# A change to a kernel

A Trainium2 kernel in raw Bass. Each change is traced through the code before it is run; then its result is given, and at the end why.

## The inputs

From the reference program:

~~~python
D_MODEL = 1024
BATCH = 1
SEQ = 1024
DEPTH = 1
N_META = 16
GLA_WIDTH = D_MODEL // 2
GLA_HEADS = 4
GLA_DV = GLA_WIDTH // GLA_HEADS
GLA_DK = GLA_DV // 2
GLA_QK = GLA_HEADS * GLA_DK
GATE_RANK = 16
GATE_NORM = 16.0
CHUNK = 64
SUB = 16
CONV_CH = D_MODEL - GLA_WIDTH
CONV_K = 3
D_FF = 4 * D_MODEL
EPS = 1e-6
PROJ_SIZES = (GLA_QK, GLA_QK, GLA_WIDTH, GLA_WIDTH, GATE_RANK, CONV_CH, CONV_CH, CONV_CH)
PROJ_WIDTH = 2 * GLA_QK + 2 * GLA_WIDTH + GATE_RANK + 3 * CONV_CH
_first_inputs = first_inputs
_narrow_inputs = first_inputs
HEAD_DIM = 64
W_FOX = (D_MODEL * 3 // 8) // HEAD_DIM * HEAD_DIM
N_HEADS_FOX = W_FOX // HEAD_DIM
CONV_CH_2 = D_MODEL // 4
W_DIL = D_MODEL - W_FOX - CONV_CH_2
N_HEADS_DIL = W_DIL // HEAD_DIM
DILATION_PAIRS = ((128, 1), (512, 4), (2048, 16))
CONV_K_2 = 31
FFN_CONV_K = 3
D_FF_2 = ((8 * D_MODEL // 3 + 127) // 128) * 128
Q_BLOCK = 128
OFF_QA = 0
OFF_KA = OFF_QA + W_FOX
OFF_VA = OFF_KA + W_FOX
OFF_FA = OFF_VA + W_FOX
def setup_inputs(seed=0):
    out = dict(first_inputs(seed))
    for name, value in second_inputs(seed + 1).items():
        if name != "x":
            out[name + "_2"] = value
    for name, value in third_inputs(seed + 2).items():
        if name != "x":
            out[name + "_3"] = value
    return out
def setup_inputs(seed=0):
    import zlib
    import numpy as np
    out = dict(_drawn_inputs(seed))
    spreads = {}
    factors = {'norm1_pre_3': 3.638, 'norm1_post_3': 3.91, 'b_pool_3': 3.636}
    for name, (base, spread) in spreads.items():
        noise = np.random.default_rng([zlib.crc32(name.encode()), seed]).standard_normal(out[name].shape)
        drawn = base * np.exp(spread * noise) if base else spread * noise
        out[name] = jnp.asarray(drawn.astype(out[name].dtype))
    for name, factor in factors.items():
        out[name] = (out[name] * factor).astype(out[name].dtype)
    return out
~~~

## The kernel

This version passes the check below. Parts that the changes do not touch are left out, as marked.

~~~python
from contextlib import ExitStack
import numpy as np
import concourse.bass as bass
from concourse import mybir
F = mybir.dt.float32
R = mybir.dt.float32r
BF = mybir.dt.bfloat16
U8 = mybir.dt.uint8
ALU = mybir.AluOpType
ACT = mybir.ActivationFunctionType
AX = mybir.AxisListType
MUL, ADD, SUB, MAX, MIN = ALU.mult, ALU.add, ALU.subtract, ALU.max, ALU.min
P = 128
S = 1024
NMETA = 16
EPS = 1e-6
# ... lines 17 to 23 stand in the diff
COLS = {}
def _columns():
    at = 0
    for name, n in (("norm_mix", 8), ("norm_mlp", 8), ("norm_final", 8), ("b_gate", 2), ("gla_norm", 1),
# ... lines 28 to 35 left out
class Count:
    def __init__(self, sem, step=1):
        self.sem, self.step, self.n, self.at = sem, step, 0, {}
    def inc(self, *names):
        self.n += self.step
        for name in names:
            assert self.at.get(name, self.n) == self.n, name
            self.at[name] = self.n
        return self.sem, self.step
    def __call__(self, name):
        return self.sem, self.at[name]
    def now(self):
        return self.sem, self.n
# ... lines 49 to 51 left out
    def wait_ge(self, sem, value):
        if value > self.passed.get(sem.name, 0):
            self.passed[sem.name] = value
            self.e.wait_ge(sem, value)
# ... lines 56 to 66 left out
def half(hf):
    return slice(512 * hf, 512 * hf + 512)
def blk(c):
    return slice(P * c, P * c + P)
def stream(d):
# ... lines 72 to 74 left out
    def mlp(up, dn, name_up, name_dn, sizes, pairs=False, aux=(), aux_at=()):
        first = [sum(sizes[:g]) for g in range(len(sizes))]
        done = [0]
# ... lines 78 to 140 left out
    w, lo = (2 * LEVELS[li], LEVELS[li]) if li < 7 else (2, li - 7)
    return ap.rearrange("p (n w) -> p n w", w=w)[:, :, lo:lo + max(1, w // 2)]
DUN = [(br, t_, u) for br in range(3) for t_ in range(3) for u in range(8)]
DSEQ = []
# ... lines 145 to 148 left out
FUN = [(t_, qd) for t_ in range(3) for qd in (1, 0)]
# ... lines 150 to 169 left out
SIZES2 = [2] + [4] * 5
FIRST2 = [sum(SIZES2[:g]) for g in range(6)]
def build(nc, d, out):
    ctx = ExitStack()
    with ctx:
        def sem(name):
            return ctx.enter_context(nc.semaphore(name))
        base = -(-nc.sbuf_base // 64) * 64
        XO, HO = base, base + 32768
        GO = HO + 65536
        WO = GO + 65536
        RO = WO + 24576
        TO = RO + 4096
        CO = TO + 12288
        def at(name, off, shape, dt=F):
            return nc.alloc_sbuf_tensor_at(name, list(shape), dt, offset=off)
# ... lines 186 to 194 left out
        X = at("X", XO, [P, 8, S])
        HH, HL = at("HH", HO, [P, 8, S], R), at("HL", HO + 32768, [P, 8, S], R)
        GH, GL = at("GH", GO, [P, 8, S], R), at("GL", GO + 32768, [P, 8, S], R)
        raw = [at(f"raw{i}", WO + 4096 * i, [P, 1024]) for i in range(4)]
        wlo = [at(f"wlo{i}", WO + 4096 * i, [P, 1024], R) for i in range(4)]
        whi = [at(f"whi{i}", WO + 16384 + 4096 * i, [P, 1024], R) for i in range(2)]
        RT = at("RT", RO, [P, S])
        T = [at(f"T{i}", TO + 4096 * i, [P, S]) for i in range(3)]
        ps = [ctx.enter_context(nc.psum_tensor(f"ps{i}", [P, 1024], F)) for i in range(3)]
        misc = ctx.enter_context(nc.psum_tensor("ps3", [P, 1024], F))
        ident = const("ident", [P, P])
        ones = const("ones", [P, P])
        identb = const("identb", [P, P], BF)
        DG2 = const("DG2", [P, NMETA])
        rms = const("rms", [P, 40])
# ... lines 210 to 221 left out
        epsc = const("epsc", [P, 1])
        rx = const("rx", [P, 8])
        pbias, lz, gains = (at("pbias", meta_at, [P, 48]), at("lz", meta_at + 192, [P, 16]),
                            at("gains", meta_at + 256, [P, 32]))
# ... lines 226 to 260 left out
        FM, SRD = at("FM", HO + 15 * 4096 + 3456, [P, 2, 4, 2]), at("SRD", HO + 15 * 4096 + 3520, [P, 8])
        SRF = at("SRF", HO + 15 * 4096 + 3552, [P, 8])
# ... lines 263 to 284 left out
        MIX = unit("MIX", GO, 8, [P, 8, S])
# ... lines 286 to 294 left out
        XR = unit("XR", HO, 0, [P, 8, S])
        ysc = nc.dram_tensor("ysc", (P, 8, S), F, kind="Internal").ap()
        sgsc = nc.dram_tensor("sgsc", (P, 4, S), F, kind="Internal").ap()
        xsc = nc.dram_tensor("xsc", (P, 8, S), F, kind="Internal").ap()
        vsc = nc.dram_tensor("vsc", (S, 384), F, kind="Internal").ap()
        msc = nc.dram_tensor("msc", (S, 36), F, kind="Internal").ap()
        wl = stream(d)
# ... lines 302 to 310 stand in the diff
        def raw_of(name):
            n = int(np.prod(wl[widx[name]][1].shape[1:]))
            return raw[widx[name] % 4][:, 0:n]
        metas = ["gr", "k0", "k1"] + [f"v{m}" for m in range(4)] + [f"{n}{m}" for m in range(4) for n in ("cc", "cx")]
# ... lines 315 to 323 left out
        slot = {}
# ... lines 325 to 362 left out
        def either(name):
            return po(name) if name in po.at else dv(name)
        def before_scores(k, i_):
            if (k, i_) == (0, 7):
                return dv("dm71")
            lo = 4 * FUN[k][1]
# ... lines 369 to 371 left out
        def side_read(x):
# ... lines 373 to 376 left out
            if x[0] == "rd sum":
                return ac("rd sd")
            if x[0] == "rf sum":
# ... lines 380 to 386 stand in the diff
            q.wait_ge(*dv("consts"))
            held = [None] * 3
            turn = [0]
            one, two = rms[:, 8:16], rms[:, 32:40]
            def take(g):
                n = turn[0] % 3
                turn[0] += 1
                if held[n]:
                    q.wait_ge(*freed(held[n]))
                held[n], slot[g] = g, n
                return ps[n]
            def weights(name, nk, m=P):
                return (whi_of(name).rearrange("p (k m) -> p k m", k=nk), wlo_of(name).rearrange("p (k m) -> p k m", k=nk))
            def begin(name, hi, lo, toks, nk, k0=0, m=P, ks=None, between=None):
                whi_, wlo_ = weights(name, nk, m)
                o_ = take(name)
                q.wait_ge(*po("lo " + name))
                ks = ks or list(range(nk))
                if name in metas:
                    meta_rows(name, whi_, wlo_, m)
                def step(n):
# ... lines 408 to 416 left out
                    for tok in toks(k0 + k):
                        q.wait_ge(*tok)
                    first, last = k == ks[0], k == ks[-1]
# ... lines 420 to 425 left out
                        i.then_inc(*pe.inc(name))
                return step
            def job(name, hi, lo, toks, nk, **more):
# ... lines 429 to 434 stand in the diff
                    if n < 8:
                        first(n)
                    if n == lag:
                        second = begin(b, hi, lo, toks, 8)
                    if second:
                        second(n - lag)
            def meta_rows(name, whi_, wlo_, m):
                n = metas.index(name)
                q.wait_ge(*(ac("meta sd") if name == "gr" else dv("zm1") if name == "v0" else ac(metas[n - 1] + " mt")))
# ... lines 444 to 462 left out
            def sums(n, last, lastb=None):
                q.wait_ge(*last)
                for b in range(8):
                    i = e.matmul(misc[:, 512 + b:513 + b], T[2][:, blk(b)], ones[:, 0:1], start=(b == 0), stop=True, skip_group_check=True)
                i.then_inc(*pe.inc(n + " ss"))
                if lastb:
                    q.wait_ge(*lastb)
                    for b in range(8):
                        i = e.matmul(misc[:, 520 + b:521 + b], T[1][:, blk(b)], ones[:, 0:1], start=False, stop=True, skip_group_check=True)
                    i.then_inc(*pe.inc(n + " ssb"))
            def spread(g, r, tok):
                o_ = take(g)
                q.wait_ge(*tok)
                for b in range(8):
                    i = e.transpose(o_[:, blk(b)], r[:, b:b + 1].broadcast_to([P, P]), ident[:])
                i.then_inc(*pe.inc(g))
            def spread_misc(g, r, *tok):
                for t in tok:
                    q.wait_ge(*t)
                for b in range(8):
                    i = e.transpose(misc[:, blk(b)], r[:, b:b + 1].broadcast_to([P, P]), ident[:])
                i.then_inc(*pe.inc(g))
            def turn8(g, src, *tok):
                o_ = take(g)
# ... lines 487 to 491 left out
            hhs, hls = [HH[:, k, :] for k in range(8)], [HL[:, k, :] for k in range(8)]
            ghs, gls = [GH[:, k, :] for k in range(8)], [GL[:, k, :] for k in range(8)]
# ... lines 494 to 497 left out
            def h1(k):
# ... lines 499 to 505 left out
            for m in range(2):
                o_ = take(f"z{m}")
# ... lines 508 to 518 left out
            def fills(name):
                for x in FILL.get(name, ()):
# ... lines 521 to 535 left out
                    elif x[0] == "meta":
                        o_ = take("kdm")
# ... lines 538 to 543 left out
                    elif x[0] == "kv":
                        o_ = take(f"kv{a}")
# ... lines 546 to 557 left out
                    elif x[0] == "front":
                        o_ = take(f"o{a}")
# ... lines 560 to 571 left out
                    elif x[0] == "back":
                        o_ = take(f"oT{a}")
# ... lines 574 to 597 left out
            def row(f):
                e.matmul(misc[:, f:f + 1], adat[:, f % 2, :], ones[:, 0:1], start=True, stop=True).then_inc(*pe.inc(f"row{f}"))
            def row_step(n):
                for f in rows:
                    if f == 0:
                        q.wait_ge(*ac("cx3 mt"))
                    q.wait_ge(*dv(f"red ada{f}"))
                    row(f)
# ... lines 606 to 636 stand in the diff
            mlp("up", "dn", [4] * 8, lambda k: [dv(f"hl2 {k}")], "n2", dv("n2 acc7"), step=row_step)
            row_step(-1)
            def h3(k):
# ... lines 640 to 687 left out
            def side_by(x):
                i = DSEQ.index(x)
                if i > 1:
                    what, m = DSEQ[i - 2]
# ... lines 692 to 854 left out
            for n, (what, g, j) in enumerate(mlp_plan("fup", "fdn", SIZES2)):
# ... lines 856 to 864 left out
                else:
                    s_ = 4 * (g % 2)
# ... lines 867 to 881 left out
            def pool_out(m):
                o_ = take(f"yb{m}")
# ... lines 884 to 894 left out
            def spatial(m):
                o_ = take(f"sp{m}")
# ... lines 897 to 900 left out
                i.then_inc(*pe.inc(f"sp{m}"))
            for m in range(4):
                job(f"zu{m}", hhs, hls, h5, 8)
                if m == 0:
                    pool_out(3)
                elif m == 1:
# ... lines 907 to 922 stand in the diff
            q.wait_ge(*dv("consts"))
            todo = list(cut)
            def highs(upto):
# ... lines 926 to 933 stand in the diff
            def square(n, k, x, *tok, g=None):
                for t in tok:
                    q.wait_ge(*t)
                if k == 0:
                    e.activation(T[2][:], x, ACT.Square).then_inc(*ac.inc(f"{n} sq0"))
                else:
                    if g is None:
                        if k > 2:
                            q.wait_ge(*either(f"{n} acc{k - 2}"))
                    elif k > 1:
                        q.wait_ge(*either(f"{n} acc{k - 1}"))
                    b = T[(k - 1) % 2] if g is None else T[0]
                    e.activation(b[:], x, ACT.Square).then_inc(*ac.inc(f"{n} sq{k}"))
# ... lines 947 to 953 left out
            def root(n, width, double=False):
                q.wait_ge(*pe(n + (" ssb" if double else " ss")))
                e.activation(rms[:, 0:8], misc[:, 512:520], ACT.Sqrt, scale=1.0 / width, bias=epsc[:]).then_inc(*ac.inc(n + " sd"))
                if double:
                    q.wait_ge(*dv(n + " s2"))
                    e.activation(rms[:, 16:24], rms[:, 16:24], ACT.Sqrt, scale=1.0 / width, bias=epsc[:]).then_inc(*ac.inc(n + " sd2"))
# ... lines 960 to 987 left out
            def high(n, x, dst, *tok, scale=1.0):
                for t in tok:
                    q.wait_ge(*t)
                e.activation(dst, x, ACT.Copy, scale=scale).then_inc(*ac.inc(n))
# ... lines 992 to 1030 left out
            def fills(name, only=None):
                for x in FILL.get(name, ()):
# ... lines 1033 to 1047 left out
                    elif x[0] == "front":
                        o_ = ps[slot[f"o{a}"]]
# ... lines 1050 to 1078 left out
            for m in range(4):
# ... lines 1080 to 1090 left out
                e.activation(T[(8 + m) % 3][:], U[:, 2:], ACT.Copy, scale=col("conv1", 3 * m + 2)).then_inc(*ac.inc(f"c1 {m}"))
# ... lines 1092 to 1098 left out
            for m in range(8):
                behind(f"wo{m}")
                if m:
                    high(f"hh2 {m - 1}", X[:, m - 1, :], HH[:, m - 1, :], dv(f"x2 {m - 1}"), dv("yl7"), pe("cb3"), scale=col("norm_mlp", m - 1))
# ... lines 1103 to 1109 stand in the diff
                    if bias:
                        e.activation(t[:], t[:], ACT.Relu, bias=bias(f)).then_inc(*ac.inc(f"{up}r{f}"))
                    q.wait_ge(*dv(f"{up}s{f}"))
                    sl = 4 * (f // 4 % 2) + f % 4
                    if f >= 8:
                        q.wait_ge(*pe(f"{dn}{f // 4 - 2}_7"))
# ... lines 1116 to 1118 left out
                    e.activation(GH[:, sl, :], t[:], ACT.Copy).then_inc(*ac.inc(f"{up}hi{f}"))
                for what, g, j in mlp_plan(up, dn, sizes):
                    if what == "up":
                        f = 4 * g + j
# ... lines 1123 to 1135 stand in the diff
                        if after:
                            after(f"{dn}{g}_{j}")
                        if g == 0 and first_copy:
                            q.wait_ge(*pe(f"{dn}0_{j}"))
# ... lines 1140 to 1148 stand in the diff
                    highs(i + 2)
            def on_last3(m):
                high(f"hh3 {m}", X[:, m, :], HH[:, m, :], dv(f"dn x7 {m}"), *([pe("up31")] if m == 0 else []), scale=gprod[:, m:m + 1])
# ... lines 1152 to 1297 left out
            for m in range(8):
                behind(f"w2o{m}")
                if m == 0:
                    q.wait_ge(*pe("rx sp"))
                    q.wait_ge(*pe("fT31 1"))
                    e.activation(RT[:], ps[slot["rx sp"]][:], ACT.Copy).then_inc(*ac.inc("rx rt", "free rx sp"))
# ... lines 1304 to 1308 left out
            def conv(f, dst):
                q.wait_ge(*dv(f"ct{f}"))
                e.activation(dst[:], T[CT[f][0]][:], ACT.Identity, scale=col("ffn_w", 3 * f + 2), bias=col("ffn_b", f)).then_inc(*ac.inc(f"ct{f}"))
            def gate2(m):
                a_ = T[CT[m][1]]
                conv(m, a_)
                q.wait_ge(*dv(f"cv{m}b"))
                e.activation(a_[:], a_[:], ACT.Silu).then_inc(*ac.inc(f"sl{m}"))
# ... lines 1317 to 1322 stand in the diff
                e.activation(GH[:, 4 * (g % 2) + j, :], T[CT[m][1]][:], ACT.Copy).then_inc(*ac.inc(f"fuphi{m}"))
            def on_last5(m):
                high(f"hh5 {m}", X[:, m, :], HH[:, m, :], dv(f"fdn x5 {m}"), *([pe("fupb21")] if m == 0 else []), scale=gprod[:, 8 + m:9 + m])
# ... lines 1326 to 1329 left out
            q.wait_ge(*dv("gains"))
# ... lines 1331 to 1373 left out
            for m in range(4):
# ... lines 1375 to 1380 left out
                e.activation(ZB[m][0][:], ZB[m][0][:], ACT.Identity, bias=pbias[:, 8 + m:9 + m]).then_inc(*ac.inc(f"zb{m}"))
                if m == 0:
                    q.wait_ge(*dv("bna"))
                    e.activation(RV[:], MV[:, :, 1], ACT.Sqrt, bias=epsc[:]).then_inc(*ac.inc("rv"))
            for m in range(4):
                behind(f"zu{m}")
                if m == 0:
                    yb(3)
                gelu(f"zu{m}", UU[:, m, :], pbias[:, m:m + 1])
            for k in range(4, 8):
# ... lines 1391 to 1418 stand in the diff
                e.tensor_tensor(o, a, b, op).then_inc(*dv.inc(*names))
            def stt(o, a, s_, b, op0, op1, *names):
                e.scalar_tensor_tensor(out=o, in0=a, scalar=s_, in1=b, op0=op0, op1=op1).then_inc(*dv.inc(*names))
            def copy(o, a, *names):
                e.tensor_copy(o, a).then_inc(*dv.inc(*names))
            def by_rt(g, dst, *names):
                q.wait_ge(*pe(g))
                e.tensor_tensor(dst, ps[slot[g]][:], RT[:], MUL).then_inc(*dv.inc("free " + g, *names))
            def low(n, x, g, hi, dst):
                q.wait_ge(*ac(n.replace("hl", "hh")))
                e.scalar_tensor_tensor(out=dst, in0=x, scalar=g, in1=hi.bitcast(F), op0=MUL, op1=SUB).then_inc(*dv.inc(n))
            def square_sum(n, k, g=None):
                if k == 0:
                    return
                b = T[(k - 1) % 2] if g is None else T[0]
                q.wait_ge(*ac(f"{n} sq{k}"))
                if k > 1:
                    q.wait_ge(*either(f"{n} acc{k - 1}"))
                e.tensor_tensor(T[2][:], T[2][:], b[:], ADD).then_inc(*dv.inc(f"{n} acc{k}"))
            def factors(n, double=False):
                s1, r1, s2_, r2, r12 = (rms[:, 8 * i:8 * i + 8] for i in range(5))
# ... lines 1440 to 1613 left out
            def to_x(name, m, *names):
                q.wait_ge(*pe(name))
                tt(X[:, m, :], ps[slot[name]][:], X[:, m, :], ADD, "free " + name, *names)
# ... lines 1617 to 1619 left out
            for m in range(8):
                q.wait_ge(*dma[f"x{m}"]("load2"))
# ... lines 1622 to 1627 left out
            def row_sum(name, f, *tok):
                q.wait_ge(*po(name))
                for t in tok:
                    q.wait_ge(*t)
                e.tensor_reduce(adat[:, f % 2, :], raw_of(name).rearrange("p (k m) -> p m k", k=8), AX.X, ADD).then_inc(*dv.inc("red " + name))
            def row_step(n):
# ... lines 1634 to 1640 stand in the diff
                    if f > 2:
                        q.wait_ge(*po(f"{up}lo{f - 3}"))
                    if bias:
                        tt(t[:], ps[slot[f"{up}{f}"]][:], RT[:], MUL, f"{up}t{f}", f"free {up}{f}")
                        q.wait_ge(*ac(f"{up}r{f}"))
                    else:
                        stt(t[:], ps[slot[f"{up}{f}"]][:], 0.0, RT[:], MAX, MUL, f"{up}t{f}", f"free {up}{f}")
                        q.wait_ge(*dv.now())
                    tt(t[:], t[:], t[:], MUL, f"{up}s{f}")
                n = 0
                for what, g, j in mlp_plan(up, dn, sizes):
                    if step:
                        step(n)
# ... lines 1654 to 1676 stand in the diff
                weigh("hl3", m, gprod[:, m:m + 1])
                square_sum("n3", m, g=True)
            mlp("up", "dn", [4] * 8, "n2", "dn x", on_last3, step=row_step)
# ... lines 1680 to 1684 left out
            for k in range(8):
                q.wait_ge(*dma[f"x{k}"]("spill1"))
            q.wait_ge(*ac("n3 rt"))
# ... lines 1688 to 1938 left out
            for m in range(4):
# ... lines 1940 to 1952 left out
                for j in range(m + 1):
                    s_ = 1 << j
                    o_ = (a_, b_)[j % 2]
# ... lines 1956 to 1981 left out
            def spatial(m):
                t = T[m % 3]
                q.wait_ge(*pe(f"sp{m}"))
# ... lines 1985 to 1995 left out
            for k in (4, 6):
                q.wait_ge(*ac(f"y3h{k}"))
                tt(HL[:, k, :], YB[:, k - 4, :], HH[:, k, :].bitcast(F), SUB, f"y3l{k}")
# ... lines 1999 to 2043 stand in the diff
            q.wait_ge(*dv("consts"))
            todo = list(cut)
            def lows(upto):
                while todo and widx[todo[0]] <= upto:
                    name = todo.pop(0)
                    q.wait_ge(*ac("hi " + name))
                    e.tensor_tensor(wlo_of(name), raw_of(name), whi_of(name).bitcast(F), SUB).then_inc(*po.inc("lo " + name))
            def behind(name):
                lows(widx[name] + 2)
            def tt(o, a, b, op, *names):
                e.tensor_tensor(o, a, b, op).then_inc(*po.inc(*names))
            def square_sum(n, k):
                q.wait_ge(*ac(f"{n} sq{k}"))
                if k > 1:
                    q.wait_ge(*either(f"{n} acc{k - 1}"))
                tt(T[2][:], T[2][:], T[(k - 1) % 2][:], ADD, f"{n} acc{k}")
# ... lines 2060 to 2064 left out
            def low(n, x, hi, dst, tok):
                q.wait_ge(*tok)
                tt(dst, x, hi.bitcast(F), SUB, n)
# ... lines 2068 to 2105 left out
            def mlp(up, dn, sizes, step=None, on_last=None, late=1):
# ... lines 2107 to 2163 left out
            for n, (what, g, j) in enumerate(mlp_plan("fup", "fdn", SIZES2)):
                if what == "up":
                    m = FIRST2[g] + j
                    behind(f"fupa{m}")
# ... lines 2168 to 2173 stand in the diff
                    row2_step(n, f"fdn{g}_{j}")
                    if g == 5 and j:
                        square_sum_b("n5", j - 1)
# ... lines 2177 to 2193 left out
            for k in (5, 7):
                low(f"y3l{k}", YB[:, k - 4, :], HH[:, k, :], HL[:, k, :], ac(f"y3h{k}"))
            for k in (1, 3):
# ... lines 2197 to 2212 stand in the diff
            def load(sem_name, o, i, name):
                e.dma_start(o, i).then_inc(*dma[sem_name].inc(name))
            def loads(upto):
                while w_todo and w_todo[0] <= upto:
                    j = w_todo.pop(0)
                    name, ap, sp_ = wl[j]
                    if j >= 4:
                        n0, _, sp0 = wl[j - 4]
# ... lines 2221 to 2225 left out
            def behind(name):
                loads(widx[name] + 4)
# ... lines 2228 to 2353 left out
            for k in range(8):
                q.wait_ge(*at_x6(k))
                load(f"x{k}", xsc[:, k, :], X[:, k, :], "spill2")
            for what, g, j in mlp_plan("fa1_", "fa2_", [4] * 8):
                behind(f"fa1_{4 * g + j}" if what == "up" else f"fa2_{g}_{j}")
                if what == "dn" and g == 7 and j == 1:
                    q.wait_ge(*pe("fa1_31"))
# ... lines 2361 to 2370 stand in the diff
        done = [c.at for c in (pe, ac, dv, po)], {n: c.at for n, c in dma.items()}
        (pe, ac, dv, po), dma = counts(Count)
        for c, a in zip((pe, ac, dv, po), done[0]):
# ... lines 2374 to 2378 left out
        def _(e):
            sync(e)
        @block.scalar
        def _(e):
            scalar(e)
        @block.vector
        def _(e):
            vector(e)
        @block.gpsimd
        def _(e):
            gpsimd(e)
        @block.tensor
        def _(e):
# ... lines 2392 to 2497 left out
~~~

## The check

Each version is built for the chip and then run in the instruction-level simulator with its race detector on. The run must end, and the outputs must be finite and agree with the reference within bounds. A version can fail by a data race, a semaphore race, a deadlock, NaN or inf, wrong values, a read of memory that it has not written, or a refusal by the build. The simulator fills memory that was never written with NaN and refuses most reads of bytes that still belong to an earlier tile.

## Change 1, to the kernel above

~~~diff
--- before.py
+++ after.py
@@ -17,7 +17,8 @@
 FF2 = 2816
 NPAIR = FF2 // 128
 ADA_AT = sorted([0, 1, 2] + [n for n in range(4, 88) if (n - 4) % 12 in (0, 1, 2, 5, 7, 9)] + [15, 27, 39])
-ROW_AT = [n for n in range(3, 62) if n % 4]
+ROW_AT = [n for n in range(2, 62) if n < 5 or n == 13 or 14 <= n < 53 and (n - 14) % 12 < 3
+          or n >= 18 and (n - 18) % 12 in range(1, 8)]
 LEVELS = (64, 32, 16, 8, 4, 2, 1)
 NEG = -1e30
 W2 = 6
@@ -302,9 +303,12 @@
         widx = {name: i for i, (name, ap, sp_) in enumerate(wl)}
         cut = [name for name, ap, sp_ in wl if sp_]
         cidx = {name: i for i, name in enumerate(cut)}
+        ring = [name for name in cut if name != "fa1_1"]
+        ridx = {name: i for i, name in enumerate(ring)}
+        WX = at("WX", GO + 4 * 4096, [P, 1024], R)
         def whi_of(name):
             n = int(np.prod(wl[widx[name]][1].shape[1:]))
-            return whi[cidx[name] % 2][:, 0:n]
+            return (WX if name == "fa1_1" else whi[ridx[name] % 2])[:, 0:n]
         def wlo_of(name):
             n = int(np.prod(wl[widx[name]][1].shape[1:]))
             return wlo[widx[name] % 4][:, 0:n]
@@ -380,7 +384,7 @@
                 return ac(f"rf sd{x[1]}")
             return dv(f"{x[0]} {x[1]} 2")
         def at_x6(k):
-            return po(f"x6 {k}") if k else dv(f"x6 {k}")
+            return po(f"x6 {k} 1")
         def tensor(e):
             q = Waits(e)
             q.wait_ge(*dma["const"]("ident"))
@@ -429,6 +433,36 @@
                 step = begin(name, hi, lo, toks, nk, **more)
                 for n in range(nk):
                     step(n)
+            def halves(names, hi, lo, toks, nk, k0=0, between=None, along=False):
+                parts = []
+                for hf in range(2):
+                    order = [(n, k) for k in range(nk) for n in range(len(names))] if along else [(n, k) for n in range(len(names)) for k in range(nk)]
+                    for n, k in order:
+                        if n == len(parts):
+                            parts.append((take(names[n]),) + weights(names[n], nk))
+                            q.wait_ge(*po("lo " + names[n]))
+                        o_, whi_, wlo_ = parts[n]
+                        if between:
+                            between(names[n], hf, k)
+                        for tok in toks(k0 + k, hf):
+                            q.wait_ge(*tok)
+                        e.matmul(o_[:, half(hf)], whi_[:, k, :], hi[k0 + k][:, half(hf)], start=k == 0, stop=False)
+                        e.matmul(o_[:, half(hf)], whi_[:, k, :], lo[k0 + k][:, half(hf)], start=False, stop=False)
+                        i = e.matmul(o_[:, half(hf)], wlo_[:, k, :], hi[k0 + k][:, half(hf)], start=False, stop=k == nk - 1)
+                        if k == nk - 1:
+                            i.then_inc(*pe.inc(names[n] if hf else names[n] + " h0"))
+            def sums_half(n, hf, at_, *tok):
+                for t in tok:
+                    q.wait_ge(*t)
+                for b in range(4):
+                    i = e.matmul(misc[:, at_ + b:at_ + b + 1], T[2][:, blk(4 * hf + b)], ones[:, 0:1], start=(b == 0), stop=True, skip_group_check=True)
+                i.then_inc(*pe.inc(f"{n} ss{hf}"))
+            def spread_half(n, hf, o_, *tok):
+                for t in tok:
+                    q.wait_ge(*t)
+                for b in range(4 * hf, 4 * hf + 4):
+                    i = e.transpose(o_[:, blk(b)], rms[:, 8 + b:9 + b].broadcast_to([P, P]), ident[:])
+                i.then_inc(*pe.inc(f"{n} sp{hf}"))
             def joined(a, b, lag, hi, lo, toks, **more):
                 first, second = begin(a, hi, lo, toks, 8, **more), None
                 for n in range(8 + lag):
@@ -606,31 +640,25 @@
                 rows.clear()
                 if n in ADA_AT:
                     rows.append(ADA_AT.index(n))
-            def mlp(up, dn, sizes, htok, norm, nlast, step=None, joint=False):
-                def norm_in(k):
-                    if k == 2:
-                        sums(norm, nlast)
-                    elif k == 5:
-                        spread_misc(norm + " sp", one, dv(norm + " r1"))
+            def mlp(up, dn, sizes, htok, norm=None, nlast=None, step=None):
                 n = 0
                 for what, g, j in mlp_plan(up, dn, sizes):
-                    if what == "up" and joint and g == 0 and j < 3:
-                        if j == 0:
-                            joined(f"{up}0", f"{up}1", 3, hhs, hls, htok)
-                        elif j == 2:
-                            job(f"{up}2", hhs, hls, htok, 8, between=norm_in)
-                    elif what == "up":
+                    if what == "up":
                         f = 4 * g + j
-                        job(f"{up}{f}", hhs, hls, htok, 8)
+                        if norm or f > 2:
+                            job(f"{up}{f}", hhs, hls, htok, 8)
                         if step:
                             step(n)
-                        if f == 0:
+                        if norm and f == 0:
                             sums(norm, nlast)
-                        if f == 1:
+                        if norm and f == 1:
                             spread(norm + " sp", one, dv(norm + " r1"))
-                    else:
+                    elif norm or (g, j) != (len(sizes) - 1, 7):
                         s_ = 4 * (g % 2)
-                        job(f"{dn}{g}_{j}", ghs, gls, lambda k: [po(f"{up}lo{4 * g + k - s_}")], sizes[g], k0=s_)
+                        if norm or (g, j) != (len(sizes) - 1, 6):
+                            job(f"{dn}{g}_{j}", ghs, gls, lambda k: [po(f"{up}lo{4 * g + k - s_}")], sizes[g], k0=s_)
+                        else:
+                            halves([f"{dn}{g}_6", f"{dn}{g}_7"], ghs, gls, lambda k, hf: [po(f"{up}lo{4 * g + k - s_}")], sizes[g], k0=s_, between=tail)
                         if step:
                             step(n)
                     n += 1
@@ -907,16 +935,36 @@
                     spatial(0)
                 if m:
                     spatial(m)
-            for m in range(8):
-                job(f"wo3{m}", hhs, hls, lambda k: [dv(f"y3l{k}") if k % 2 == 0 else po(f"y3l{k}")], 8,
-                    ks=[4, 5, 6, 7, 0, 1, 2, 3])
+            y3 = [dv(f"y3l{k}") if k % 2 == 0 else po(f"y3l{k}") for k in range(8)]
+            for m in range(6):
+                job(f"wo3{m}", hhs, hls, lambda k: [y3[k]], 8, ks=[4, 5, 6, 7, 0, 1, 2, 3])
                 if m == 0:
                     spread("n5 one", one, dv("n5 r12"))
-            sums("nm", dv("nm acc7"))
-            spread("nm sp", one, dv("nm r1"))
-            mlp("fa1_", "fa2_", [4] * 8, lambda k: [dv(f"hl6 {k}")], "nx", dv("nx acc7"), joint=True)
-            sums("nf", dv("nf acc7"))
-            spread("nf sp", one, dv("nf r1"))
+            def mix_norm(name, hf, k):
+                if (name, hf, k) == ("wo36", 1, 4):
+                    sums_half("nm", 0, 512, dv("nm acc7 h0"))
+                elif (name, hf, k) == ("wo37", 1, 1):
+                    spread_half("nm", 0, misc, dv("nm r1 h0"))
+            halves(["wo36", "wo37"], hhs, hls, lambda k, hf: [y3[k]], 8, between=mix_norm)
+            def next_norm(name, hf, k):
+                if (name, hf, k) == ("fa1_0", 0, 3):
+                    sums_half("nm", 1, 512, dv("nm acc7 h1"), ac("nm sd h0"))
+                elif (name, hf, k) == ("fa1_0", 0, 7):
+                    spread_half("nm", 1, misc, dv("nm r1 h1"))
+                elif (name, hf, k) == ("fa1_0", 1, 4):
+                    sums_half("nx", 0, 0, dv("nx acc7 h0"), dv("mixn 7 0"))
+            halves(["fa1_0", "fa1_1", "fa1_2"], hhs, hls, lambda k, hf: [dv(f"hl6 {k} {hf}")], 8, between=next_norm, along=True)
+            sums_half("nx", 1, 512, dv("nx acc7 h1"), dv("mixn 7 1"))
+            spread_half("nx", 0, misc, dv("nx r1 h0"))
+            spread_half("nx", 1, misc, dv("nx r1 h1"))
+            def tail(name, hf, k):
+                if (name, hf, k) == ("fa2_7_7", 1, 1):
+                    sums_half("nf", 0, 512, dv("nf acc7 h0"))
+                elif (name, hf, k) == ("fa2_7_7", 1, 3):
+                    spread_half("nf", 0, misc, dv("nf r1 h0"))
+            mlp("fa1_", "fa2_", [4] * 8, lambda k: [])
+            sums_half("nf", 1, 512, dv("nf acc7 h1"), ac("nf sd h0"))
+            spread_half("nf", 1, misc, dv("nf r1 h1"))
         def scalar(e):
             q = Waits(e)
             q.wait_ge(*dma["const"]("ident"))
@@ -926,8 +974,10 @@
                 while todo and widx[todo[0]] <= upto:
                     name = todo.pop(0)
                     q.wait_ge(*dma[f"w{widx[name] % 4}"](name))
-                    if cidx[name] >= 2:
-                        q.wait_ge(*pe(cut[cidx[name] - 2]))
+                    if name == "fa1_1":
+                        q.wait_ge(*pe("wo30"))
+                    elif ridx[name] >= 2:
+                        q.wait_ge(*pe(ring[ridx[name] - 2]))
                     e.activation(whi_of(name), raw_of(name), ACT.Copy).then_inc(*ac.inc("hi " + name))
             def behind(name):
                 highs(widx[name] + 2)
@@ -1103,7 +1153,7 @@
                     square("n2", m - 1, X[:, m - 1, :])
             high("hh2 7", X[:, 7, :], HH[:, 7, :], dv("x2 7"), scale=col("norm_mlp", 7))
             square("n2", 7, X[:, 7, :])
-            def mlp(up, dn, sizes, norm, pre, bias=None, first_copy=None, after=None, on_last=None, rt_free=(), late=1):
+            def mlp(up, dn, sizes, norm, pre, bias=None, first_copy=None, after=None, on_last=None, rt_free=()):
                 def drain(f):
                     t = T[f % 3]
                     q.wait_ge(*dv(f"{up}t{f}"))
@@ -1123,13 +1173,16 @@
                         behind(f"{up}{f}")
                         if after:
                             after(f"{up}{f}")
-                        if f == late - 1:
+                        if f == 0 and norm:
                             root(norm, 1024)
-                        elif f == late:
+                        elif f == 1 and norm:
                             to_rt(norm, *rt_free)
-                            for n in range(f + 1):
+                            drain(0)
+                            drain(1)
+                        elif f == 2 and not norm:
+                            for n in range(3):
                                 drain(n)
-                        elif f > late:
+                        elif f > 1:
                             drain(f)
                     else:
                         behind(f"{dn}{g}_{j}")
@@ -1140,9 +1193,10 @@
                             for t_ in first_copy[1](j):
                                 q.wait_ge(*t_)
                             e.activation(X[:, j, :], ps[slot[f"{dn}0_{j}"]][:], ACT.Copy).then_inc(*ac.inc(f"{first_copy[0]} {j}", f"free {dn}0_{j}"))
-                        if g == len(sizes) - 1 and j:
+                        if g == len(sizes) - 1 and j and (norm or j < 7):
                             on_last(j - 1)
-                on_last(7)
+                if norm:
+                    on_last(7)
             def after_row(name):
                 i = widx[name] + 1
                 if i < len(wl) and not wl[i][2]:
@@ -1317,6 +1371,9 @@
             def hidden2(g, j):
                 m = FIRST2[g] + j
                 conv(NPAIR + m, T[CT[NPAIR + m][1]])
+                if g and j == SIZES2[g] - 1:
+                    for j_ in range(3 if g == 1 else 1):
+                        behind(f"fdn{g - 1}_{j_}")
                 q.wait_ge(*dv(f"fups{m}"))
                 if g > 1 and j == 0:
                     q.wait_ge(*pe(f"fdn{g - 2}_7"))
@@ -1391,28 +1448,69 @@
                 high(f"y3h{k}", YB[:, k - 4, :], HH[:, k, :], ac(f"yb{k - 4}"), pe("zu3"))
             for k in range(4):
                 high(f"y3h{k}", UU[:, k, :], HH[:, k, :], dv(f"uu{k}"))
-            for m in range(8):
+            def mixed(m, hf=None):
+                h = slice(0, S) if hf is None else half(hf)
+                tag = "" if hf is None else f" h{hf}"
+                o_ = ps[slot[f"wo3{m}"]][:, h]
+                q.wait_ge(*pe(f"wo3{m} h0" if hf == 0 else f"wo3{m}"))
+                if m > 2 and hf != 1:
+                    q.wait_ge(*dv(f"nm acc{m - 2}" if m < 7 else "nm acc5"))
+                t = T[(m - 1) % 2] if m else T[2]
+                e.activation(t[:, h], o_, ACT.Square).then_inc(*ac.inc(f"nm sq{m}{tag}"))
+                e.activation(MIX[:, m, h], o_, ACT.Copy, scale=gains[:, 8 + m:9 + m]).then_inc(*ac.inc(f"mix{m}{tag}", *([] if hf == 0 else [f"free wo3{m}"])))
+            def root_half(n, hf, at_):
+                q.wait_ge(*pe(f"{n} ss{hf}"))
+                e.activation(rms[:, 4 * hf:4 * hf + 4], misc[:, at_:at_ + 4], ACT.Sqrt, scale=1.0 / 1024, bias=epsc[:]).then_inc(*ac.inc(f"{n} sd h{hf}"))
+            for m in range(6):
                 behind(f"wo3{m}")
-                q.wait_ge(*pe(f"wo3{m}"))
                 if m == 0:
                     q.wait_ge(*dv("y3l2"))
                     q.wait_ge(*po("y3l3"))
-                square("nm", m, ps[slot[f"wo3{m}"]][:], *([dv("uu3")] if m == 0 else []))
-                e.activation(MIX[:, m, :], ps[slot[f"wo3{m}"]][:], ACT.Copy, scale=gains[:, 8 + m:9 + m]).then_inc(*ac.inc(f"mix{m}", f"free wo3{m}"))
-            root("nm", 1024)
+                    q.wait_ge(*dv("uu3"))
+                mixed(m)
+            mixed(6, 0)
+            mixed(7, 0)
+            root_half("nm", 0, 512)
+            mixed(6, 1)
+            behind("wo36")
+            highs(widx["fa1_1"])
             done = 0
-            for k in range(8):
-                high(f"hh6 {k}", X[:, k, :], HH[:, k, :], at_x6(k), pe("wo37"), scale=gains[:, 16 + k:17 + k])
-                if k in (0, 1, 2, 4, 6):
-                    square("nx", done, X[:, done, :], *([pe("nm sp")] if k == 0 else []))
-                    done += 1
-            for k in range(done, 8):
-                square("nx", k, X[:, k, :])
+            for hf in range(2):
+                h = half(hf)
+                for k in range(8):
+                    high(f"hh6 {k} {hf}", X[:, k, h], HH[:, k, h], po(f"x6 {k} {hf}"), pe("wo37"), scale=gains[:, 16 + k:17 + k])
+                    if (k, hf) == (1, 0):
+                        mixed(7, 1)
+                        highs(widx["fa1_2"])
+                    elif (k, hf) == (5, 0):
+                        root_half("nm", 1, 512)
+                    elif (k, hf) == (7, 1):
+                        root_half("nx", 0, 0)
+                    t = T[(k - 1) % 2] if k else T[2]
+                    if k == 0:
+                        q.wait_ge(*pe(f"nm ss{hf}"))
+                    elif k > 2:
+                        q.wait_ge(*either(f"nx acc{k - 2} h{hf}"))
+                    else:
+                        q.wait_ge(*dv(f"nm acc7 h{hf}"))
+                    e.activation(t[:, h], X[:, k, h], ACT.Square).then_inc(*ac.inc(f"nx sq{k} h{hf}"))
+            root_half("nx", 1, 512)
+            for hf in range(2):
+                q.wait_ge(*pe(f"nx sp{hf}"))
+                e.activation(RT[:, half(hf)], misc[:, half(hf)], ACT.Copy).then_inc(*ac.inc("nx rt" if hf else "nx rt0"))
             def on_last7(m):
                 square("nf", m, X[:, m, :], dv(f"fa2_ x7 {m}"), *([po("fa1_lo31")] if m == 0 else []))
-            mlp("fa1_", "fa2_", [4] * 8, "nx", [pe("wo37"), at_x6(7)], bias=lambda f: pbias[:, 12 + f:13 + f],
-                late=2, first_copy=("fa2_ x0", lambda j: [dma[f"x{j}"]("spill2"), dv("nx acc7")]), on_last=on_last7, rt_free=[dv("uu3")])
-            root("nf", 1024)
+                e.activation(X[:, m, :], X[:, m, :], ACT.Copy, scale=gains[:, 24 + m:25 + m]).then_inc(*ac.inc(f"xg {m}"))
+            mlp("fa1_", "fa2_", [4] * 8, None, [pe("wo37"), at_x6(7)], bias=lambda f: pbias[:, 12 + f:13 + f],
+                first_copy=("fa2_ x0", lambda j: [dma[f"x{j}"]("spill2"), dv("nx acc7 h1")]), on_last=on_last7)
+            for hf in range(2):
+                h = half(hf)
+                for m in (6, 7):
+                    q.wait_ge(*dv(f"fa2_ x7 {m} h{hf}"))
+                    q.wait_ge(*dv("nf acc4" if m == 6 else "nf acc5"))
+                    e.activation(T[(m - 1) % 2][:, h], X[:, m, h], ACT.Square).then_inc(*ac.inc(f"nf sq{m} h{hf}"))
+                    e.activation(X[:, m, h], X[:, m, h], ACT.Copy, scale=gains[:, 24 + m:25 + m]).then_inc(*ac.inc(f"xg {m} h{hf}"))
+                root_half("nf", hf, 512)
         def vector(e):
             q = Waits(e)
             def tt(o, a, b, op, *names):
@@ -1634,7 +1732,7 @@
                 if n in ADA_AT:
                     f = ADA_AT.index(n)
                     row_sum(f"ada{f}", f, *([pe(f"row{f - 2}")] if f > 1 else []))
-            def mlp(up, dn, sizes, norm, x_name, on_last, bias=False, step=None, first=None, late=1):
+            def mlp(up, dn, sizes, norm, x_name, on_last, bias=False, step=None, first=None):
                 def drain(f):
                     t = T[f % 3]
                     q.wait_ge(*pe(f"{up}{f}"))
@@ -1654,23 +1752,29 @@
                     n += 1
                     if what == "up":
                         f = 4 * g + j
-                        if f == late - 1:
+                        if f == 0 and norm:
                             factors(norm)
-                        elif f == late:
+                        elif f == 1 and norm:
                             q.wait_ge(*ac(norm + " rt"))
-                            for m in range(f + 1):
+                            drain(0)
+                            drain(1)
+                        elif f == 2 and not norm:
+                            q.wait_ge(*ac("nx rt"))
+                            for m in range(3):
                                 drain(m)
-                        elif f > late:
+                        elif f > 1:
                             drain(f)
                     elif g or not first:
                         if g > 1 or g and not first:
                             q.wait_ge(*dv(f"{x_name}{g - 1} {j}"))
                         elif g:
                             q.wait_ge(*first(j))
-                        to_x(f"{dn}{g}_{j}", j, f"{x_name}{g} {j}")
-                        if g == len(sizes) - 1 and j:
+                        if norm or g < len(sizes) - 1 or j < 6:
+                            to_x(f"{dn}{g}_{j}", j, f"{x_name}{g} {j}")
+                        if g == len(sizes) - 1 and j and (norm or j < 7):
                             on_last(j - 1)
-                on_last(7)
+                if norm:
+                    on_last(7)
             def on_last3(m):
                 if m == 0:
                     q.wait_ge(*pe("up31"))
@@ -1999,45 +2103,70 @@
             for k in (0, 2):
                 q.wait_ge(*ac(f"y3h{k}"))
                 tt(HL[:, k, :], UU[:, k, :], HH[:, k, :].bitcast(F), SUB, f"y3l{k}")
-            for m in range(8):
+            def add_half(n, k, hf):
+                h = half(hf)
+                q.wait_ge(*ac(f"{n} sq{k} h{hf}"))
+                if k > 1:
+                    q.wait_ge(*(dv(f"{n} acc5") if k == 6 and n != "nx" else either(f"{n} acc{k - 1} h{hf}")))
+                tt(T[2][:, h], T[2][:, h], T[(k - 1) % 2][:, h], ADD, f"{n} acc{k} h{hf}")
+            def factors_half(n, hf):
+                q.wait_ge(*ac(f"{n} sd h{hf}"))
+                e.reciprocal(rms[:, 8 + 4 * hf:12 + 4 * hf], rms[:, 4 * hf:4 * hf + 4]).then_inc(*dv.inc(f"{n} r1 h{hf}"))
+            for m in range(6):
                 square_sum("nm", m)
                 if m == 0:
                     q.wait_ge(*pe("n5 one"))
                     for k in range(8):
                         q.wait_ge(*ac(f"n5 sqb7"))
                         stt(X[:, k, :], X[:, k, :], col("g_final", k), ps[slot["n5 one"]][:], MUL, MUL, f"x5n {k}", *(("free n5 one",) if k == 7 else ()))
-            factors("nm")
-            q.wait_ge(*pe("nm sp"))
-            def x_ready(k):
-                q.wait_ge(*at_x6(k))
-                low(f"hl6 {k}", X[:, k, :], gains[:, 16 + k:17 + k], HH[:, k, :], HL[:, k, :])
-            for k in range(8):
-                q.wait_ge(*ac(f"mix{k}"))
-                tt(MIX[:, k, :], MIX[:, k, :], ps[slot["nm sp"]][:], MUL, f"mixn {k}", *(("free nm sp",) if k == 7 else ()))
-                if k == 0:
-                    q.wait_ge(*dv.now())
-                    tt(X[:, k, :], X[:, k, :], MIX[:, k, :], ADD, f"x6 {k}")
-                elif k == 2:
-                    x_ready(0)
-                elif k > 2:
-                    x_ready(k - 2)
-            x_ready(6)
-            x_ready(7)
-            for k in range(3, 8):
-                square_sum("nx", k)
+            add_half("nm", 6, 0)
+            add_half("nm", 7, 0)
+            factors_half("nm", 0)
+            add_half("nm", 6, 1)
+            for hf in range(2):
+                h = half(hf)
+                q.wait_ge(*pe(f"nm sp{hf}"))
+                for n in range(11):
+                    if n < 8:
+                        q.wait_ge(*ac(f"mix{n}" if n < 6 else f"mix{n} h{hf}"))
+                        tt(MIX[:, n, h], MIX[:, n, h], misc[:, h], MUL, f"mixn {n} {hf}")
+                    if 2 <= n < 10:
+                        k = n - 2
+                        q.wait_ge(*ac(f"hh6 {k} {hf}"))
+                        stt(HL[:, k, h], X[:, k, h], gains[:, 16 + k:17 + k], HH[:, k, h].bitcast(F), MUL, SUB, f"hl6 {k} {hf}")
+                    if n > 3 and n % 2 == 0:
+                        add_half("nx", n - 3, hf)
+                    if (n, hf) == (3, 0):
+                        add_half("nm", 7, 1)
+                    elif (n, hf) == (7, 0):
+                        factors_half("nm", 1)
+            factors_half("nx", 0)
+            factors_half("nx", 1)
             def on_last7(m):
                 square_sum("nf", m)
             def first_copy_x(j):
                 return ac(f"fa2_ x0 {j}")
-            mlp("fa1_", "fa2_", [4] * 8, "nx", "fa2_ x", on_last7, bias=True, first=first_copy_x, late=2)
-            factors("nf")
-            q.wait_ge(*pe("nf sp"))
-            for k in range(8):
-                stt(X[:, k, :], X[:, k, :], gains[:, 24 + k:25 + k], ps[slot["nf sp"]][:], MUL, MUL, f"xo {k}", *(("free nf sp",) if k == 7 else ()))
-                if k % 2:
-                    q.wait_ge(*dma[f"xr{k}"](f"xr{k}"))
-                    q.wait_ge(*dv.now())
-                    tt(XR[:, k, :], XR[:, k, :], X[:, k, :], ADD, f"out {k}")
+            mlp("fa1_", "fa2_", [4] * 8, None, "fa2_ x", on_last7, bias=True, first=first_copy_x)
+            for hf in range(2):
+                h = half(hf)
+                for m in (6, 7):
+                    name = f"fa2_7_{m}"
+                    q.wait_ge(*pe(name if hf else name + " h0"))
+                    q.wait_ge(*dv(f"fa2_ x6 {m}"))
+                    tt(X[:, m, h], ps[slot[name]][:, h], X[:, m, h], ADD, f"fa2_ x7 {m} h{hf}")
+                for m in (6, 7):
+                    add_half("nf", m, hf)
+                factors_half("nf", hf)
+            for hf in range(2):
+                h = half(hf)
+                q.wait_ge(*pe(f"nf sp{hf}"))
+                for k in range(8):
+                    q.wait_ge(*ac(f"xg {k}" if k < 6 else f"xg {k} h{hf}"))
+                    tt(X[:, k, h], X[:, k, h], misc[:, h], MUL, f"xo {k} {hf}")
+                    if k in (2, 5, 7):
+                        q.wait_ge(*dma[f"xr{k}"](f"xr{k}"))
+                        q.wait_ge(*dv.now())
+                        tt(XR[:, k, h], XR[:, k, h], X[:, k, h], ADD, f"out {k} {hf}")
         def gpsimd(e):
             q = Waits(e)
             q.wait_ge(*dma["const"]("ident"))
@@ -2168,6 +2297,9 @@
                     behind(f"fupb{m}")
                     row2_step(n, f"fupb{m}")
                     sl = 4 * (g % 2) + j
+                    if g and j == SIZES2[g] - 1:
+                        for j_ in range(3 if g == 1 else 1):
+                            behind(f"fdn{g - 1}_{j_}")
                     low(f"fuplo{m}", T[CT[m][1]][:], GH[:, sl, :], GL[:, sl, :], ac(f"fuphi{m}"))
                 else:
                     behind(f"fdn{g}_{j}")
@@ -2197,16 +2329,25 @@
                 low(f"y3l{k}", UU[:, k, :], HH[:, k, :], HL[:, k, :], ac(f"y3h{k}"))
             for m in range(8):
                 behind(f"wo3{m}")
-            for k in range(1, 8):
-                q.wait_ge(*dv(f"mixn {k}"))
-                tt(X[:, k, :], X[:, k, :], MIX[:, k, :], ADD, f"x6 {k}")
-                if k in (3, 5):
-                    square_sum("nx", k // 2)
+            lows(widx["fa1_2"])
+            for hf in range(2):
+                h = half(hf)
+                for n in range(10):
+                    if n < 8:
+                        q.wait_ge(*dv(f"mixn {n} {hf}"))
+                        tt(X[:, n, h], X[:, n, h], MIX[:, n, h], ADD, f"x6 {n} {hf}")
+                    k = n - 2
+                    if k > 0 and k % 2 == 0 and k < 8:
+                        q.wait_ge(*ac(f"nx sq{k} h{hf}"))
+                        q.wait_ge(*dv(f"nx acc{k - 1} h{hf}"))
+                        tt(T[2][:, h], T[2][:, h], T[(k - 1) % 2][:, h], ADD, f"nx acc{k} h{hf}")
             mlp("fa1_", "fa2_", [4] * 8, late=2)
-            for k in range(0, 8, 2):
-                q.wait_ge(*dv(f"xo {k}"))
-                q.wait_ge(*dma[f"xr{k}"](f"xr{k}"))
-                tt(XR[:, k, :], XR[:, k, :], X[:, k, :], ADD, f"out {k}")
+            for hf in range(2):
+                h = half(hf)
+                for k in (0, 1, 3, 4, 6):
+                    q.wait_ge(*dv(f"xo {k} {hf}"))
+                    q.wait_ge(*dma[f"xr{k}"](f"xr{k}"))
+                    tt(XR[:, k, h], XR[:, k, h], X[:, k, h], ADD, f"out {k} {hf}")
         def sync(e):
             q = Waits(e)
             w_todo = list(range(len(wl)))
@@ -2361,10 +2502,11 @@
                     for k in range(8):
                         q.wait_ge(*dma[f"x{k}"]("spill2"))
                         load(f"xr{k}", XR[:, k, :], xsc[:, k, :], f"xr{k}")
-            for k in range(8):
-                q.wait_ge(*(dv(f"out {k}") if k % 2 else po(f"out {k}")))
-                load("out", out[:, k, :], XR[:, k, :], f"out {k}")
-            q.wait_ge(*dma["out"]("out 7"))
+            for hf in range(2):
+                for k in range(8):
+                    q.wait_ge(*(dv if k in (2, 5, 7) else po)(f"out {k} {hf}"))
+                    load("out", out[:, k, half(hf)], XR[:, k, half(hf)], f"out {k} {hf}")
+            q.wait_ge(*dma["out"]("out 7 1"))
         (pe, ac, dv, po), dma = counts(Draft)
         for fn in (tensor, scalar, vector, gpsimd, sync):
             fn(Tally())
~~~

### Trace

1. Hunks, in the diff's order.
 - `ROW_AT`: which mlp steps run ada rows (adat, misc bank 0).
 - `ring`, `ridx`, `WX`: `fa1_1` leaves the two-slot `whi` ring and takes GO+16384, which is `GH[:, 4]`.
 - `at_x6`: now `po("x6 k 1")`.
 - Tensor helpers `halves`, `sums_half`, `spread_half`: half-wide products in `ps`, sums and spreads in `misc`.
 - Tensor `mlp`: the `norm=None` form skips ups 0 to 2 and splits `fa2_7_6`/`fa2_7_7`.
 - Tensor tail: wo36/wo37 and fa1_0..2 in halves, with the nm, nx and nf norms per half.
 - Scalar `highs`: ring waits by `ridx`; `fa1_1` waits `pe("wo30")`.
 - Scalar `mlp`, `hidden2`: late drains; extra `behind` calls for fdn.
 - Scalar tail: `mixed`, `root_half`, `hh6 k hf`, `nx sq`, `nx rt`, `xg`.
 - Vector `mlp` and tail: `add_half`, `factors_half`, `mixn n hf`, `hl6 k hf`, `xo`, `out`.
 - GpSimd: fdn `behind` calls; `lows(widx["fa1_2"])`; `x6 n hf`; outputs per half.
 - Sync: output stores per half.

2. Does `WX` overwrite live bytes? It is 4096 bytes at GO+16384, the fifth 4 KiB slot of `GH`. `MIX` starts at unit 8, which reads as GO+32768, so it lies clear. The placement of YB and UU is in left-out lines. The copy into `WX` waits `pe("wo30")`; wo30 waits all eight `y3[k]`, so every y3 high and low has read its source by then. The next writer is the drain of f=4 (`sl = 4`), which follows `fa1_4` on PE and hence `fa1_1`. That closes it.

3. Is PSUM `misc` shared safely? It is 1024 fp32, two banks: columns 0–511 and 512–1023.
 - `nm ss0` writes 512:516 and `root_half("nm", 0, 512)` reads it. `nm sp0` writes bank 0 after `nm r1 h0`.
 - `nm ss1` writes 512:516 again after `ac("nm sd h0")`. `nm sp1` fills bank 1 after `nm r1 h1`, which follows the read by `nm sd h1`.
 - `nx ss0` goes to column 0 after `mixn 7 0`, the last reader of bank 0; `nx ss1` goes to 512 after `mixn 7 1`.
 - `start=(b == 0)` clears the bits of one bank. The Trainium skill's PSUM page says that such a clear covers the whole 2 KiB bank and leaves data alone, so columns 1 to 3 overwrite. No collision appears here.

4. Are the `ps` halves safe? ACT reads `ps[slot][:, 0:512]` for `wo36 h0` while PE writes 512:1024. Each tensor spans two 2 KiB banks, so the two engines use different banks. `free wo36` is raised only when `hf` is 1, after both reads. Closed.

5. Are the T buffers reused early in `mixed`? m=3 uses T[0] and waits `nm acc1`; m=6 uses T[1] and waits `nm acc4`; m=7 uses T[0] and waits `nm acc5`. These are the readers of the previous contents.

6. ACT order from m=0, run by hand. `behind(f"wo3{m}")` is `highs(widx + 2)`: m=4 makes `hi wo36`, m=5 makes `hi wo37`. Then come `mixed(6, 0)`, `mixed(7, 0)`, `root_half("nm", 0, 512)`, `mixed(6, 1)`, `behind("wo36")` (up to fa1_0) and `highs(widx["fa1_1"])`. PE reaches each needed point: `nm ss0` stands at (wo36, 1, 4) and needs only `nm acc7 h0`, which follows `mixed(7, 0)`. So ACT reaches the `hh6` loop with `hi fa1_0` and `hi fa1_1` made and `hi fa1_2` not made.

7. The ACT loop at hf=0, k=0 begins with `high(f"hh6 {k} {hf}", ..., po(f"x6 {k} {hf}"), pe("wo37"), ...)`. ACT therefore waits for `x6 0 0` from GpSimd. At k=1 it waits for `x6 1 0`. Only after those does it reach `if (k, hf) == (1, 0): mixed(7, 1); highs(widx["fa1_2"])`, the first place in the ACT stream whose bound admits fa1_2. So `hi fa1_2` stands after waits on `x6 0 0` and `x6 1 0`.

8. GpSimd order at the same place. `for m in range(8): behind(f"wo3{m}")` runs `lows(widx + 2)`, and m=7 goes two past wo37, up to fa1_1. Next comes `lows(widx["fa1_2"])`, before the loop that holds `tt(X[:, n, h], X[:, n, h], MIX[:, n, h], ADD, f"x6 {n} {hf}")`. `lows` pops fa1_2 and executes `q.wait_ge(*ac("hi " + name))`, that is `ac("hi fa1_2")`. So `x6 0 0` stands after a wait on `hi fa1_2`.

9. Do steps 7 and 8 form a cycle? GpSimd waits for `hi fa1_2` and has not issued `x6 0 0`; ACT waits for `x6 0 0` and has not issued `hi fa1_2`. Three escapes need testing.
 - Is fa1_2 perhaps not in `cut`, so that `lows` skips it? `halves(["fa1_0", "fa1_1", "fa1_2"], ...)` waits `po("lo " + names[n])`, whose only visible producer is `lows` over `cut`. It must be there.
 - Could an earlier call on ACT have made `hi fa1_2`? The largest earlier bound is `highs(widx["fa1_1"])`, and the separate later call for fa1_2 shows that it comes after fa1_1, as the plan's up order does. The list itself is built in left-out lines.
 - Could the counter pass early? `ac` counts increments in ACT order, and the `hi fa1_2` value lies above everything that ACT issues before `hh6 0 0`, so the target cannot be met. The Trainium skill's PSUM page describes the ScalarE and GpSimd queues as strict FIFO, and the blocked wait precedes the needed instruction in each stream.
 No escape holds, so the cycle closes on every schedule.

10. What else stands still: PE enters `halves` with `along=True`, where trips k=0, n=0, 1, 2 take three slots and wait `lo fa1_0`, `lo fa1_1`, `lo fa1_2`. It stops at n=2. DVE can do `mixn 0 0` through `mixn 1 0` after `nm sp0`, then at n=2, after `mixn 2 0`, waits `hh6 0 0`. Sync waits at `at_x6(0)`, which is `po x6 0 1`. None of them can raise either counter in the cycle.

11. Remaining places, briefly. `rms` is kept apart by half: `nx r1 h0` overwrites 8:12 after DVE waited `nm sp0`, and `nf r1` follows `nx rt`. In the nf tail, acc6 on h0 waits `nf acc5`, and `nf sq6` waits `nf acc4`, the reader of T[1]. Each output half is stored after its own `out k hf`, by DVE for k in 2, 5, 7 and by GpSimd for the rest, the same split on both sides. No fault appears here.

12. Forecast: the one fault found is the ACT–GpSimd cycle over `hi fa1_2` and `x6 0 0`. It does not depend on timing, and it is met before any output is stored. The run should stop with all engines waiting, unless the left-out weight list orders fa1_2 ahead of fa1_1.

Verdict before the run: it deadlocks (chance of passing: 4 in 100).

### Result

The version deadlocked.

~~~text
DeadlockException: Deadlock detected!
simulate(): machine quiescent with 20 timeline(s) still parked — deadlock:
  core 0 I-1015: parked on SemWait { wait: SyncWait { sync_type: semaphore, id: 103, ant_name: Some("pool_done"), wait_mode: sem_ge_imm, wait_value: Some(498), wait_reg: None }, receive_overhead_ns: 0 }
  core 0 I-21859: parked on SemWait { wait: SyncWait { sync_type: semaphore, id: 102, ant_name: Some("dve_done"), wait_mode: sem_ge_imm, wait_value: Some(1233), wait_reg: None }, receive_overhead_ns: 29 }
  core 0 I-3439: parked on SemWait { wait: SyncWait { sync_type: semaphore, id: 103, ant_name: Some("pool_done"), wait_mode: sem_ge_imm, wait_value: Some(487), wait_reg: None }, receive_overhead_ns: 4 }
  core 0 I-6510: parked on SemWait { wait: SyncWait { sync_type: semaphore, id: 101, ant_name: Some("act_done"), wait_mode: sem_ge_imm, wait_value: Some(972), wait_reg: None }, receive_overhead_ns: 7 }
  core 0 I-7964: parked on SemWait { wait: SyncWait { sync_type: semaphore, id: 101, ant_name: Some("act_done"), wait_mode: sem_ge_imm, wait_value: Some(977), wait_reg: None }, receive_overhead_ns: 35 }
[cut]
~~~

## Trying a fix

Steps 7 to 9 found this. GpSimd is parked on `act_done` 977, `hi fa1_2`; ACT on `pool_done` 487, `x6 0 0`. DVE's 972 is `hh6 0 0`, Sync's 498 `x6 0 1`. GpSimd's `lows(widx["fa1_2"])` must follow `x6 1 0`. The message is cut.

~~~diff
--- before.py
+++ after.py
@@ -2330,5 +2330,4 @@
             for m in range(8):
                 behind(f"wo3{m}")
-            lows(widx["fa1_2"])
             for hf in range(2):
                 h = half(hf)
@@ -2337,4 +2336,6 @@
                         q.wait_ge(*dv(f"mixn {n} {hf}"))
                         tt(X[:, n, h], X[:, n, h], MIX[:, n, h], ADD, f"x6 {n} {hf}")
+                    if (n, hf) == (1, 0):
+                        lows(widx["fa1_2"])
                     k = n - 2
                     if k > 0 and k % 2 == 0 and k < 8:
~~~

ACT receives `x6 0 0` and `x6 1 0`, runs `mixed(7, 1)` and makes `hi fa1_2`; GpSimd then makes `lo fa1_2` before PE's `nm ss1` is needed by ACT at k=5. The later `nx` sums alternate without a visible cycle. The remaining risk is a race or a wrong value in the normalisations or the halved tail, which the deadlock kept from running, or in the left-out lines. A pass is likelier than not. Chance of passing: 80 in 100.

The patched version passed the check.

The run confirms that the cycle is gone and shows no fault behind it; the patched version was not run on a chip. The patch cures the fault and keeps the early copy, giving up only the making of `lo fa1_2` before `x6 0 0` and `x6 1 0`. GpSimd's call must follow `x6 1 0` only while ACT's order stays as it is. ACT's `highs(widx["fa1_2"])` could instead stand before its `hh6` loop, as by the printed lines it needs no `x6` (not run). No other printed place needs mending.

## Why change 1 failed

The rule is the code's own: program order plus the waits. An engine that waits must not stand before the instruction that its partner needs in order to raise the counter. Before the change, GpSimd reached fa1_2 only after all its `x6` adds, in `mlp`, so ACT could pass its `hh6` loop first. The Trainium skill's PSUM page has both queues as strict FIFO, so a chip would hang too (not run).

The trace in hindsight. Steps 7 to 9 decided it and hold. Step 10 is false where it says PE "stops at n=2" on `lo fa1_2`: at k=0, n=0, after `lo fa1_0`, the token wait for `hl6 0 0` comes first, and `hl6 0 0` needs `hh6 0 0`. The `dve_done` 1233 entry fits that, and none of the five printed entries would be a wait for `lo fa1_2`, which counts to 486. Step 1 gives `ROW_AT` the ada rows, but the printed `row_step` lines read `ADA_AT` for those; no printed line reads `ROW_AT`. This has no part in the cycle. Step 2's place for MIX and step 9's list order rest on left-out lines; the failing run settles the order. The patched version's pass bears out that steps 3 to 5 and 11 missed no fault that the check can see.

To carry over. When a wait for another engine's copy is moved ahead of a loop, find where that engine issues the copy and check that nothing before it there waits, directly or through another engine, for the loop's own outputs.
